# A change to a kernel

A Trainium2 kernel in Tile. Each change is traced through the code before it is run; then its result is given, and at the end why.

## The inputs

From the reference program:

~~~python
D_MODEL = 1024
BATCH = 1
SEQ = 256
DEPTH = 1
CHUNK = 64
Q_BLOCK = 2 * CHUNK
HEAD_DIM = 64
N_FOX_HEADS = 8
N_SB_HEADS = 8
FOX_WIDTH = N_FOX_HEADS * HEAD_DIM
SB_WIDTH = N_SB_HEADS * HEAD_DIM
MIX_WIDTH = FOX_WIDTH + SB_WIDTH
IN_COLS = 3 * FOX_WIDTH + N_FOX_HEADS + 3 * SB_WIDTH
PEER_HEADS = 8
PEER_N_KEYS = 128
PEER_N_EXPERTS = PEER_N_KEYS * PEER_N_KEYS
PEER_TOPK = 16
PEER_D_KEY = 256
PEER_HALF = PEER_D_KEY // 2
PEER_TOKEN_BLOCK = 128
N_MOD = 6
EPS = 1e-6
DEPTH_2 = 2
N_EVEN = (DEPTH_2 + 1) // 2
N_ODD = DEPTH_2 // 2
DIFF_HEADS = 4
DIFF_QK_DIM = 64
DIFF_V_DIM = 2 * DIFF_QK_DIM
ATTN_Q_BLOCK = 128
MOBA_HEADS = 4
MOBA_HEAD_DIM = 128
MOBA_BLOCK = 256
MOBA_TOPK = 3
MOBA_Q_CHUNK = 64
DIFF_QK_W = DIFF_HEADS * 2 * DIFF_QK_DIM
DIFF_V_W = DIFF_HEADS * DIFF_V_DIM
MOBA_W = MOBA_HEADS * MOBA_HEAD_DIM
HY_IN_W = 2 * DIFF_QK_W + DIFF_V_W + 3 * MOBA_W
HY_MIX_W = DIFF_V_W + MOBA_W
GLA_HEADS = 4
GLA_K_W = D_MODEL // 2
GLA_V_W = D_MODEL
GLA_GATE_RANK = 16
def setup_inputs(seed=0):
    out = dict(first_inputs(seed))
    for name, value in second_inputs(seed + 1).items():
        if name != "x":
            out[name + "_2"] = value
    return out
def setup_inputs(seed=0):
    import zlib
    import numpy as np
    out = dict(_drawn_inputs(seed))
    spreads = {}
    factors = {'diff_lambda_2': 4.63, 'diff_subln_2': 8.0, 'gla_b_gate_2': 8.0, 'gla_norm_2': 8.0}
    for name, (base, spread) in spreads.items():
        noise = np.random.default_rng([zlib.crc32(name.encode()), seed]).standard_normal(out[name].shape)
        drawn = base * np.exp(spread * noise) if base else spread * noise
        out[name] = jnp.asarray(drawn.astype(out[name].dtype))
    for name, factor in factors.items():
        out[name] = (out[name] * factor).astype(out[name].dtype)
    return out
~~~

## The kernel

This version passes the check below. Parts that the changes do not touch are left out, as marked.

~~~python
import math
from contextlib import ExitStack
import concourse.bass as bass
from concourse import act_sets
from concourse import mybir
F32 = mybir.dt.float32
F32R = mybir.dt.float32r
BF16 = mybir.dt.bfloat16
U32 = mybir.dt.uint32
U8 = mybir.dt.uint8
AF = mybir.ActivationFunctionType
ALU = mybir.AluOpType
AX = mybir.AxisListType
P = 128
T = 256
D = 1024
KD = 8
NEG = -1e30
ALPHA = 4 ** 0.25
# ... lines 20 to 26 stand in the diff
HD = 64
LATE = [None, None] + ["wx"] * 4
NBIG = 10
EXP_LN = [s.name for s in act_sets.SETS].index("natural_log_exp_and_others")
_COLS = [("c", 8), ("b_ada", 48), ("g_mix", 8), ("g_ffn", 8), ("g_fox", 1), ("g_sb", 1), ("b_f", 1),
         ("b_gate", 4), ("gla_norm", 2), ("subln", 1), ("mg", 16), ("mb", 16), ("fg", 16), ("fb", 16), ("g_fin", 8)]
_CO = {}
# ... lines 34 to 38 left out
_CC = [("ident", 128), ("foxm", 128), ("sbm", 128), ("negu", 128), ("ones", 128), ("nones", 128),
# ... lines 40 to 43 left out
    _KO[_n] = (_o, _w)
    _o += _w
NCONST = _o
LEVELS = [64, 32, 16, 8, 4, 2, 1, 0]
class Kern:
# ... lines 49 to 55 stand in the diff
        self.n += 1
        return f"{s}_{self.n}"
    def t(self, pool, shape, dt=F32, tag=None, bufs=None):
        return pool.tile(shape, dt, name=self.nm(tag), tag=tag, **({} if bufs is None else {"bufs": bufs}))
    def pa(self):
# ... lines 61 to 68 left out
    def col(self, name, j=0, w=1):
        o, _ = _CO[name]
        return self.cols[:, o + j:o + j + w]
    def cst(self, name):
        o, w = _KO[name]
        return self.const[:, o:o + w]
    def load(self, src):
        raw = self.t(self.pw, [P, 1024], F32, "raw", bufs=4)
        self.loaded = self.nc.sync.dma_start(raw, src)
        return raw
# ... lines 79 to 88 stand in the diff
        else:
# ... lines 90 to 110 stand in the diff
               for k in range(KD)]
        self.last = ins[-1]
        return ins
    def rows(self, acc, W, XT, tb, first, last, halves=(0, 1)):
        mm = self.nc.tensor.matmul
        xh = XT[0][:, tb * P:(tb + 1) * P]
        xl = XT[1][:, tb * P:(tb + 1) * P]
        ops = [(xh, W[0]), (xh, W[1]), (xl, W[0])]
        ins = []
        for i, (x, w) in enumerate(ops):
            for hf in halves:
                ins.append(mm(acc[hf], x, w[:, hf * 512:(hf + 1) * 512], start=first and i == 0, stop=last and i == 2))
        return ins
    def rows_exact(self, acc, W, x, first, last):
        for hf in range(2):
            self.nc.tensor.matmul(acc[hf], x, W[:, hf * 512:(hf + 1) * 512], start=first, stop=last)
    def modulate(self, X, blocks, a, b, back):
        nc = self.nc
        for g in range(0, KD, 4):
            tp = self.pg()
            for j in range(4):
                nc.tensor.transpose(tp[:, j * P:(j + 1) * P], blocks[g + j], self.cst("ident"))
            for j in range(4):
                k, src = g + j, tp[:, j * P:(j + 1) * P]
                if j % 2:
                    nc.vector.tensor_scalar(X[:, k, :], src, a[:, k:k + 1], b[:, k:k + 1], op0=ALU.mult, op1=ALU.add)
                else:
                    nc.scalar.activation(X[:, k, :], src, AF.Identity, scale=a[:, k:k + 1], bias=b[:, k:k + 1])
        for g in range(0, KD, 4):
            tp = self.pg()
            for j in range(4):
                nc.tensor.transpose(tp[:, j * P:(j + 1) * P], X[:, g + j, :], self.cst("ident"))
            nc.scalar.copy(back[:, g * P:(g + 4) * P], tp)
    def accumulate(self, num, stag, W, X, done, early=0, pin=6, prev=lambda n, tb: ()):
        acc = [[self.pacc() for _ in range(2)] for _ in range(2)]
        held, begun = [], []
        for n in range(num):
            x = X(n)
            l = n - (num - stag)
            w = W(n, l if l >= 0 else None)
# ... lines 151 to 154 left out
            self.after(front[0], prev(n, 0))
            begun += front
            if early and n == early - 1:
                self.after(begun[6], self.turned)
            if early - 1 <= n < num - stag:
                for n, w, x in held:
                    self.after(self.rows(acc[1], w, x, 1, n == 0, n == num - 1)[0], prev(n, 1))
                held = []
        self.turned, self.front = [], front[-1]
        if done:
            done(0, acc[0])
        for hf in range(2):
            for j, (n, w, x) in enumerate(held):
                mm = self.rows(acc[1], w, x, 1, n == 0, n == num - 1, (hf,))[0]
                self.after(mm, prev(n, 1))
                if hf and j == pin:
                    self.after(mm, self.turned)
# ... lines 172 to 190 stand in the diff
            for tb in range(2):
                ts = slice(tb * P, (tb + 1) * P)
                for b, W in held:
                    for k in range(2):
                        xh, xl = X[0][:, 2 * b + k, ts], X[1][:, 2 * b + k, ts]
                        begun.append(mm(acc[tb], xh, W[0][:, k, :], start=b + k == 0, stop=False))
                        begun.append(mm(acc[tb], xh, W[1][:, k, :], start=False, stop=False))
                        begun.append(mm(acc[tb], xl, W[0][:, k, :], start=False, stop=b == 3 and k == 1))
            held = []
        self.after(begun[8], self.turned)
        for tb in range(2):
            put(tb, acc[tb])
    def rsqrt(self, v, n, r=None):
# ... lines 204 to 211 left out
        if r is not None:
# ... lines 213 to 215 left out
        nc.vector.scalar_tensor_tensor(out, t, 1.5, z, op0=ALU.add, op1=ALU.mult)
        return out
    def xtiles(self):
        return (self.t(self.px, [P, KD, T], F32R, "xh"), self.t(self.px, [P, KD, T], F32R, "xl"))
    def transpose_split(self, X, blocks, tb, ks, a, b=None):
        nc = self.nc
        hi, lo = X
        ts = slice(tb * P, (tb + 1) * P)
        for g in range(0, len(ks), 4):
            tp = self.pg()
            for j in range(g, min(g + 4, len(ks))):
                self.turned.append(nc.tensor.transpose(tp[:, (j - g) * P:(j - g + 1) * P], blocks[j], self.cst("ident")))
            n = min(4, len(ks) - g)
            f = self.t(self.ps, [P, 4, P], F32, "xf", bufs=2)
            for j in range(n):
                k = ks[g + j]
                src = tp[:, j * P:(j + 1) * P]
# ... lines 233 to 242 left out
            kk = slice(ks[g], ks[g] + st * (n - 1) + 1, st)
# ... lines 244 to 249 left out
    def cut(self, x):
        return [x[:, k * P:(k + 1) * P] for k in range(KD)]
    def exp_ln_tables(self, prev):
        nc = self.nc
        load = nc.scalar.add_instruction(mybir.InstLoadActFuncSet(
            name=nc.get_next_instruction_name(), ins=[], outs=[], act_func_set_id=EXP_LN))
        self.after(load, prev)
    def after(self, ins, prev):
        for p in prev:
            self.tc.add_manual_dep(ins.ins, p.ins.name, mybir.DependencyInfo(
                mybir.DependencyClass.NoSync, mybir.DependencyReason.DATA), reason="order")
    def rms_rows(self, x, eps, out):
# ... lines 262 to 266 left out
        nc.vector.tensor_scalar(v, ss, 1.0 / D, eps, op0=ALU.mult, op1=ALU.add)
        r = self.rsqrt(v, 1)
        nc.vector.tensor_scalar(out, x, r, None, op0=ALU.mult)
    def bcast_row(self, src):
        b = self.t(self.pq, [P, D], F32, "bc", bufs=2)
        self.nc.sync.dma_start(b, src.to_broadcast([P, D]))
        return b
    def run(self, upto=99):
        nc, tc = self.nc, self.tc
        PS = bass.MemoryType.PSUM
        with ExitStack() as es:
# ... lines 278 to 284 left out
            self.psg = pool("psg", 2, space=PS)
            self.psc = pool("psc", 4, space=PS)
            self.pd = pool("pd", 1, space=bass.MemoryType.DRAM)
            self.setup()
# ... lines 289 to 295 stand in the diff
                for n, phase in enumerate((self.hybrid, lambda: self.ffn(0), self.gla, lambda: self.ffn(1))):
                    if upto < 3 + n:
                        return
                    with tc.tile_pool(name=f"p{n}", bufs=1) as self.pe:
                        phase()
    def setup(self):
        nc, A = self.nc, self.A
# ... lines 303 to 307 left out
        for tb in range(2):
# ... lines 309 to 314 left out
    def mod_steps(self, j, acc):
        nc = self.nc
        for k, w in enumerate(self.pairs(self.A["w_ada"][j // 5])):
            if k == 0:
                nc.vector.tensor_scalar(acc, w, self.cs[:, k:k + 1], None, op0=ALU.mult)
            else:
                nc.vector.scalar_tensor_tensor(acc, w, self.cs[:, k:k + 1], acc, op0=ALU.mult, op1=ALU.add)
# ... lines 322 to 325 left out
    def mod_affine(self, g, a, b):
        nc = self.nc
        for n, o in ((0, b), (1, a)):
            m = self.t(self.ps, [P, 8], F32, "m8")
            for k, w in enumerate(self.pairs(self.A["w_ada_t"][1, :, n])):
                self.mod_dot(w, m[:, k:k + 1])
                if k < KD - 1:
# ... lines 333 to 340 left out
    def mod_bcast_steps(self, j, out, acc):
        nc = self.nc
        nc.sync.dma_start(out, self.A["b_ada"][0:1, j * 1024:(j + 1) * 1024].to_broadcast([P, D]))
        for k, _ in enumerate(self.mod_steps(j, acc)):
            if k == KD - 1:
                for hf in range(2):
                    ps = self.pg()
                    nc.tensor.matmul(ps, self.cst("ones"), acc[:, hf * 512:(hf + 1) * 512], start=True, stop=True)
                    nc.vector.tensor_tensor(out[:, hf * 512:(hf + 1) * 512], ps, out[:, hf * 512:(hf + 1) * 512], ALU.add)
            yield
    def first_block(self, es):
        nc, tc, A = self.nc, self.tc, self.A
        mixing = self.tc.tile_pool(name="pe", bufs=1, side="right")
        self.pe = self.ph = mixing.__enter__()
        self.nh = 2
        self.cs = self.t(self.pc, [P, 8], F32, "cs")
        self.cb = self.t(self.po, [P, D], F32, "xt", bufs=2)
        silu = nc.scalar.activation(self.cs, self.col("c", 0, 8), AF.Silu)
        self.exp_ln_tables([silu])
        for hf in range(2):
            ps = self.pacc()
            for r in range(4):
                nc.tensor.matmul(ps[:, r * P:(r + 1) * P], self.cs[:, 4 * hf + r:4 * hf + r + 1].to_broadcast([P, P]),
                                 self.cst("ident"), start=True, stop=True)
            nc.vector.tensor_copy(self.cb[:, hf * 512:(hf + 1) * 512], ps)
        xn = []
        for tb in range(2):
            o = self.t(self.pe, [P, D], F32, "gt") if tb else self.t(self.po, [P, D], F32, "xn")
            self.rms_rows(self.x[tb], 1e-6, o)
            xn.append(o)
        nc.vector.tensor_copy(self.identb, self.cst("ident"))
        nc.vector.tensor_copy(self.foxmb, self.cst("foxm"))
        nc.vector.tensor_copy(self.sbmb, self.cst("sbm"))
        xT = self.t(self.pe, [P, KD, T], F32, "V")
        for tb in range(2):
            for g in range(0, KD, 4):
                tp = self.pacc()
                for j in range(4):
                    nc.tensor.transpose(tp[:, j * P:(j + 1) * P], xn[tb][:, (g + j) * P:(g + j + 1) * P], self.cst("ident"))
                (nc.vector.tensor_copy if g else nc.scalar.copy)(xT[:, g:g + 4, tb * P:(tb + 1) * P],
                                                                 tp.rearrange("p (k t) -> p k t", k=4))
        X = self.xtiles()
        vacc = [[self.pacc() for _ in range(2)] for _ in range(2)]
        quad = [self.pa(), self.pa()]
        sc1 = self.t(self.pe, [P, 8], F32, "sc1")
        nc.vector.tensor_scalar(sc1, self.col("b_ada", 8, 8), 1.0, None, op0=ALU.add)
# ... lines 387 to 394 stand in the diff
            nc.vector.tensor_tensor(ab[:, 0:1], mp[:, 0:1], self.col("b_ada", k), ALU.add)
            nc.vector.scalar_tensor_tensor(ab[:, 1:2], mp[:, 1:2], sc1[:, k:k + 1], self.col("g_mix", k),
                                           op0=ALU.add, op1=ALU.mult)
            f = self.t(self.po, [P, T], F32, "w1", bufs=NW1)
# ... lines 399 to 402 left out
            if k % 2 == 0:
                qw = [w.rearrange("p (k q n) -> p k q n", k=2, q=4) for w in self.wblock(A["w_in_q"][k // 2])]
            for q in range(4):
# ... lines 406 to 408 left out
                kw = dict(skip_group_check=True)
                mm(out, L[0], xk[0], start=k == 0 and q % 2 == 0, stop=False, **kw)
                mm(out, L[0], xk[1], start=False, stop=False, **kw)
                mm(out, L[1], xk[0], start=False, stop=k == KD - 1, **kw)
            W = self.load(A["w_in_v"][k])
            for tb in range(2):
                self.rows_exact(vacc[tb], W, f[:, tb * P:(tb + 1) * P], k == 0, k == KD - 1)
        def ft(i):
            ps = self.pa()
            self.feat(ps[:, :T], A["w_in_f"][i], X)
            return ps[:, :T]
        def qtile(ps):
            qs = [self.t(self.pe, [P, 2, P], F32, f"q{tb}", bufs=(8 if tb else 3)) for tb in range(2)]
            for tb in range(2):
                for j in range(2):
                    nc.scalar.mul(qs[tb][:, j, :], ps[:, tb * P:(tb + 1) * P], self.cst("qm")[:, j:j + 1])
            return qs
        def ktile(ps):
            k = self.t(self.pe, [P, T], F32, "kt", bufs=8)
            nc.scalar.copy(k, ps)
            return k
        z = self.t(self.pe, [16, T], F32, "fz")
        nc.vector.tensor_scalar(z, quad[0][0:16, :T], self.col("b_f")[0:16], None, op0=ALU.add)
# ... lines 432 to 445 left out
        V = self.t(self.pe, [P, 2, D], F32, "V")
        for tb in range(2):
            for hf in range(2):
                (nc.vector.tensor_copy if hf else nc.scalar.copy)(V[:, tb, hf * 512:(hf + 1) * 512], vacc[tb][hf])
        V = [V[:, 0], V[:, 1]]
        a2, b2 = (self.t(self.pc, [P, 8], F32, n) for n in ("a2", "b2"))
        gt1 = self.t(self.pe, [P, D], F32, "gt")
        def mods():
            yield from self.mod_affine("g_ffn", a2, b2)
            yield from self.mod_bcast_steps(2, gt1, self.t(self.po, [P, D], F32, "xn"))
        def unit(i, tb, Y, pool, tpool):
# ... lines 457 to 463 left out
            self.mix_norm(i, o[:, :256], S, Y)
            yield
        order = [0, 4, 1, 5, 2, 6, 3, 7]
        def out_proj(tb, Y):
            acc = [self.pacc() for _ in range(2)]
            ws = self.pairs(A["w_out"]) if tb == 0 else (self.load(A["w_out"][n]) for n in range(KD))
            for n, (k, W) in enumerate(zip(order, ws)):
                self.rows_exact(acc, W, Y[:, k, :], n == 0, n == KD - 1)
            x = self.x[tb]
            y = self.t(self.po, [P, D], F32, "xn")
            for hf in range(2):
                sl = slice(hf * 512, (hf + 1) * 512)
                nc.vector.tensor_tensor(y[:, sl], acc[hf], gt1[:, sl], ALU.mult)
                nc.vector.tensor_tensor(x[:, sl], y[:, sl], x[:, sl], ALU.add)
            o = self.t(self.po, [P, D], F32, "xn")
            self.rms_rows(x, 1e-6, o)
            if tb == 0:
                self.X2 = self.t(self.px, [P, 2, KD, P], F32, "xh")
# ... lines 482 to 497 stand in the diff
        X2 = [out_proj(0, Y0), None]
        self.xt = xt
        qt = {}
        def query(tb, g):
# ... lines 502 to 520 stand in the diff
            for i in range(4):
                yield from unit(i, 1, Y1, self.pa, self.pacc)
            X2[1] = out_proj(1, Y1)
            mixing.__exit__(None, None, None)
            self.ph = es.enter_context(tc.tile_pool(name="ph", bufs=1, side="right", reuse_waits="tile"))
# ... lines 526 to 531 left out
        def done(tb, acc):
            x = self.x[tb]
            y = self.t(self.po, [P, D], F32, "xn")
            for hf in range(2):
                sl = slice(hf * 512, (hf + 1) * 512)
                nc.vector.tensor_tensor(y[:, sl], acc[hf], gt2[:, sl], ALU.mult)
                nc.vector.tensor_tensor(y[:, sl], y[:, sl], x[:, sl], ALU.add)
            self.rms_rows(y, 1e-6, x)
            self.transpose_split(self.X3, self.cut(x), tb, range(KD), lambda k: self.col("g_fin", k))
# ... lines 541 to 543 left out
        rest, routed, acc, self.slot = second(), {}, {}, 0
        self.pex = None
        self.turned = []
        query(0, 0)
        for n in range(2):
            for _ in route(n):
                pass
        gt2 = self.t(self.po, [P, D], F32, "gt2")
        gate = self.mod_bcast_steps(5, gt2, self.t(self.po, [P, D], F32, "ex", bufs=NEX))
        for _ in range(KD - 1):
            next(gate)
        for g in range(1, 4):
            query(0, g)
        next(gate)
        for n in range(16):
            tb, h = divmod(n, 8)
            if h == 0:
                acc[tb] = [self.pacc() for _ in range(2)]
            nxt = route(n + 2) if n < 14 else iter(())
            for step, _ in enumerate(self.experts(tb, *routed.pop(n), acc[tb], h == 0, h == 7)):
                if step % PACE[0] == PACE[1]:
                    next(rest, None)
                next(nxt, None)
            for _ in nxt:
                pass
            if h == 7:
                if tb == 0:
                    self.turned = []
                    self.X3 = self.xtiles()
# ... lines 573 to 578 stand in the diff
        per = lambda t: t.rearrange("p (h d) -> p h d", h=4)
        m = self.t(self.pe, [P, 256], F32, "mix", bufs=2)
        nc.scalar.activation(m, o, AF.Square)
        ss = self.t(self.ps, [P, 8], F32, "hss")[:, :4]
        nc.vector.tensor_reduce(ss, per(m), AX.X, ALU.add)
        v = self.t(self.ps, [P, 8], F32, "hv")[:, :4]
        nc.vector.scalar_tensor_tensor(v, S, 1e-6, S, op0=ALU.mult, op1=ALU.mult)
        nc.vector.scalar_tensor_tensor(v, ss, 1.0 / HD, v, op0=ALU.mult, op1=ALU.add)
        f = self.rsqrt(v, 4)
        nc.vector.tensor_tensor(per(m), per(o), f.unsqueeze(2).to_broadcast([P, 4, HD]), ALU.mult)
        tp = self.pg()
        for kind in range(2):
            nc.tensor.transpose(tp[:, kind * P:(kind + 1) * P], m[:, kind * P:(kind + 1) * P], self.cst("ident"))
        for kind, gain in enumerate((self.col("g_fox"), self.col("g_sb"))):
            k, src = i + 4 * kind, tp[:, kind * P:(kind + 1) * P]
            nc.scalar.mul(Y[:, k, :], src, gain)
    def pair_av(self, o, c, p, V, c0, tb, first):
        for kb in range(tb + 1):
            ins = self.nc.tensor.matmul(o[:, c:c + HD], p[:, kb * P:(kb + 1) * P], V[kb][:, c0:c0 + HD], start=not first,
                                        stop=kb == tb, skip_group_check=True)
            self.after(ins, first)
            first = first or [ins]
        return first
    def fox_pair(self, i, tb, q, k, V, F2, o, S, pool, tpool, first):
        nc = self.nc
        mm = nc.tensor.matmul
        kw = dict(skip_group_check=True)
        Fq, Fk = F2
        w, ts = (tb + 1) * P, slice(tb * P, (tb + 1) * P)
        L = pool()
        for j in range(2):
            h, c = 2 * i + j, j * w
            F = self.t(self.pe, [16, T], F32, "Fh", bufs=2)
            nc.scalar.mul(F[:, :w], Fk[:, :w], self.cst("e8")[0:16, h:h + 1])
            mm(L[:, c:c + w], q[:, j, :], k[:, :w], start=j == 0, stop=False, **kw)
            mm(L[:, c:c + w], Fq[:, ts], F[:, :w], start=False, stop=False, **kw)
            mm(L[:, c + tb * P:c + w], self.identb, self.foxmb, start=False, stop=True, **kw)
# ... lines 616 to 621 left out
        tp = tpool()
        for n in range(2 * (tb + 1)):
            nc.tensor.transpose(tp[:, n * P:(n + 1) * P], p[:, n * P:(n + 1) * P], self.cst("ident"))
# ... lines 625 to 628 left out
    def sb_pair(self, i, tb, q, k, V, F2, o, S, pool, tpool, first):
        nc = self.nc
        mm = nc.tensor.matmul
        kw = dict(skip_group_check=True)
# ... lines 633 to 654 left out
    def head_norm(self, o, eps, out, r=None):
        nc = self.nc
        _, a, h, dh = o.shape
        nh = a * h
# ... lines 659 to 683 left out
    def probs_t(self, p, pool=None):
        nc = self.nc
        tp = (pool or self.pg)()
        for i in range(3):
            nc.tensor.transpose(tp[:, i * P:(i + 1) * P], p[:, i * P:(i + 1) * P], self.cst("ident"))
# ... lines 689 to 691 left out
    def av(self, o, pt, V, c0, w, c, step, first):
        mm = self.nc.tensor.matmul
        kw = dict(skip_group_check=True)
# ... lines 695 to 707 left out
    def top16(self, src, vals, idx):
        nc = self.nc
        w = self.t(self.po, [P, 256], F32, "w1", bufs=NW1)[:, :src.shape[1]]
        nc.vector.max(vals[:, 0:8], src)
        nc.vector.max_index(idx[:, 0:8], vals[:, 0:8], src)
        nc.vector.match_replace(w, vals[:, 0:8], src, NEG)
        nc.vector.max(vals[:, 8:16], w)
        nc.vector.max_index(idx[:, 8:16], vals[:, 8:16], w)
    def route(self, h, q, routed, n):
        nc = self.nc
        keys = self.t(self.po, [P, 256], F32, "keys", bufs=2)
        nc.sync.dma_start(keys, self.A["keys"][:, h * 256:(h + 1) * 256])
        ps = self.pg()
        for p in range(2):
            self.scores = nc.tensor.matmul(ps[:, p * P:(p + 1) * P], q[p], keys[:, p * P:(p + 1) * P], start=True, stop=True)
        sc = self.t(self.po, [P, 256], F32, "w1", bufs=NW1)
        nc.scalar.copy(sc, ps[:, 0:256])
        hv = self.t(self.po, [P, 2, 16], F32, "hv2", bufs=2)
        hx = self.t(self.po, [P, 2, 16], U32, "hx", bufs=2)
# ... lines 727 to 730 left out
        cand = self.t(self.po, [P, 16, 16], F32, "w1", bufs=NW1)
        nc.vector.tensor_tensor(cand, hv[:, 0, :].unsqueeze(2).to_broadcast([P, 16, 16]),
                                hv[:, 1, :].unsqueeze(1).to_broadcast([P, 16, 16]), ALU.add)
        tv = self.t(self.po, [P, 16], F32, "tv", bufs=2)
        tp = self.t(self.po, [P, 16], U32, "tp", bufs=2)
        self.top16(cand.rearrange("p a b -> p (a b)"), tv, tp)
        yield
        pos = self.t(self.po, [P, 2, 16], U32, "pos", bufs=2)
        nc.vector.tensor_scalar(pos[:, 0, :], tp, 4, None, op0=ALU.logical_shift_right)
        nc.vector.tensor_scalar(pos[:, 1, :], tp, 15, None, op0=ALU.bitwise_and)
        io = self.cst("iota16")
        I = self.t(self.po, [P, 2, 16], F32, "I", bufs=2)
        for p in range(2):
            m = self.t(self.po, [P, 16, 16], F32, "w1", bufs=NW1)
            nc.vector.tensor_tensor(m, io.unsqueeze(1).to_broadcast([P, 16, 16]),
                                    pos[:, p, :].unsqueeze(2).to_broadcast([P, 16, 16]), ALU.is_equal)
# ... lines 747 to 755 stand in the diff
        nc.scalar.activation(gate, tv, AF.Exp, bias=nm, accum_out=s)
        nc.vector.reciprocal(s, s)
        nc.vector.tensor_scalar(gate, gate, s, None, op0=ALU.mult)
        routed[n] = ids, gate
    def experts(self, tb, ids, gate, acc, first, last):
        nc = self.nc
        for j0 in range(0, 16, GQ):
            yield
            d = self.t(self.po, [P, GQ], F32, "d", bufs=4)
            rows = []
            for j in range(GQ):
                self.slot += 1
                own = self.pex is None or self.slot % (NEX + NEX2) < NEX
                r = self.t(self.po if own else self.pex, [P, 2 * D], F32, "ex", bufs=NEX if own else NEX2)
                nc.gpsimd.indirect_dma_start(out=r, out_offset=None, in_=self.A["ex"],
                                             in_offset=bass.IndirectOffsetOnAxis(ap=ids[:, j0 + j:j0 + j + 1], axis=0))
# ... lines 772 to 775 left out
            a = self.t(self.po, [P, GQ], F32, "ga", bufs=4)
            nc.scalar.activation(a, d, AF.Gelu)
            nc.vector.tensor_tensor(a, a, gate[:, j0:j0 + GQ], ALU.mult)
            for j in range(GQ):
                dg = self.t(self.po, [P, P], F32, "dg", bufs=NDG)
                self.dg = nc.scalar.mul(dg, self.cst("ident"), a[:, j:j + 1])
                for hf in range(2):
                    nc.tensor.matmul(acc[hf], dg, rows[j][:, D + hf * 512:D + (hf + 1) * 512],
                                     start=first and j0 + j == 0, stop=last and j0 + j == 15)
    def residual_norm(self, n, l, final=False):
# ... lines 786 to 789 left out
        X = None if final else self.xtiles()
        gc, bc = ("mg", "mb") if n == 0 else ("fg", "fb")
        def done(tb, acc):
# ... lines 793 to 795 left out
            for hf in range(2):
                sl = slice(hf * 512, (hf + 1) * 512)
                nc.vector.scalar_tensor_tensor(y[:, sl], x[:, sl], ALPHA, acc[hf], op0=ALU.mult, op1=ALU.add)
                nc.vector.bn_stats(st[:, hf, :], y[:, sl])
# ... lines 800 to 802 left out
            nc.vector.tensor_scalar(v, mv[:, 1:2], 1e-5, None, op0=ALU.add)
            if final:
                for hf in range(2):
                    sl = slice(hf * 512, (hf + 1) * 512)
                    nc.vector.scalar_tensor_tensor(y[:, sl], y[:, sl], mv[:, 0:1], g[:, sl], op0=ALU.subtract, op1=ALU.mult)
                r = self.rsqrt(v, 1)
                for hf in range(2):
                    sl = slice(hf * 512, (hf + 1) * 512)
                    nc.vector.scalar_tensor_tensor(y[:, sl], y[:, sl], r, b[:, sl], op0=ALU.mult, op1=ALU.add)
                    nc.sync.dma_start(self.A["out"][0, tb * P:(tb + 1) * P, sl], y[:, sl])
                return
            r = self.rsqrt(v, 1)
            nc.vector.tensor_scalar(y, y, mv[:, 0:1], r, op0=ALU.subtract, op1=ALU.mult)
# ... lines 816 to 823 stand in the diff
    def values(self, srcs, X):
        nc = self.nc
        acc = self.token_major(srcs, X, early=3)
        V = []
        for tb in range(2):
            v = self.t(self.pe, [P, D], F32, "V", bufs=2)
            for hf in range(2):
                (nc.vector.tensor_copy if hf else nc.scalar.copy)(v[:, hf * 512:(hf + 1) * 512], acc[tb][hf])
            V.append(v)
        return V
    def rope(self, n, X, tab):
        nc = self.nc
        ps = self.pa()
        for r in range(2):
            self.feat(ps[:, r * T:(r + 1) * T], self.A["hy_f"][n + r], X)
        src = ps.rearrange("p (r t) -> p r t", r=2)
        cs = self.t(self.pe, [P, 2, 2, T], F32, "big", bufs=NBIG)
        for s in range(2):
# ... lines 842 to 849 stand in the diff
        L = pool()
        kw = dict(skip_group_check=True)
        q, k = q[p0:p0 + w], k[p0:p0 + w]
        for r in range(2):
            mm(L[:, 0:128], q[:, r, 0:128], k[:, r, 0:128], start=r == 0, stop=False, **kw)
            mm(L[:, 128:384], q[:, r, 128:256], k[:, r, :], start=False, stop=False, **kw)
        self.masked = self.causal_mask(L)
        return L
    def hybrid(self):
        nc, A = self.nc, self.A
        X = self.X3
# ... lines 861 to 867 stand in the diff
        nc.sync.dma_start(tab.rearrange("p a t -> p (a t)"), A["rope"])
        lm = self.t(self.pe, [P, 4, 64], F32, "lam")
        nc.sync.dma_start(lm.rearrange("p a t -> p (a t)"), A["lam"].to_broadcast([P, 256]))
        pr = self.t(self.pe, [P, 2, 64], F32, "lamp")
# ... lines 872 to 874 left out
        nc.vector.tensor_reduce(ls, pr, AX.X, ALU.add)
        nc.scalar.activation(ls, ls, AF.Exp)
        lam = self.t(self.pe, [P, 1], F32, "lam1")
        nc.vector.scalar_tensor_tensor(lam, ls[:, 0:1], 0.8 - 0.6 * math.exp(0.0), ls[:, 1:2], op0=ALU.add, op1=ALU.subtract)
        td, tm = (tab[:, 0, :], tab[:, 1, :]), (tab[:, 2, :], tab[:, 3, :])
        V = self.values([A["hy_v"][kk] for kk in range(KD)], X)
        Y = [self.t(self.pe, [P, KD, T], F32R, f"y{n}") for n in range(2)]
        sub = self.t(self.pe, [P, 1], F32, "sub8")
        nc.vector.tensor_scalar(sub, self.col("subln"), 1.0 - (0.8 - 0.6 * math.exp(0.0)), None, op0=ALU.mult)
        one = self.cst("ones")[:, 0:1]
        outs, made = [A["hy_out"][k * P:(k + 1) * P, :] for k in range(KD)], {}
        def split(*kk):
            made.update((k, self.wblock(outs[k], tag="wx")) for k in kk)
        for n in range(2):
            if n:
                split(4, 5)
# ... lines 891 to 898 left out
            for tb in range(2):
                self.transpose_split(Y, [m[:, tb, 0, :], m[:, tb, 1, :]], tb, [2 * n, 2 * n + 1], lambda k: sub)
        for n in range(2):
            if n == 0:
                split(6, 7)
# ... lines 904 to 917 left out
        self.X4, done = self.residual_norm(0, 0)
        turned, masked = self.turned[-1], self.masked
        self.token_major(outs, Y, LATE, done, made=made,
                         prev=lambda n, tb: {'.': [], 'B': [masked], 'D': [av], 'E': [turned], 'F': [self.front] if tb and n > 1 else []}['..BBBB....DEFF..'[8 * tb + n]])
    def diff_head(self, h, q, k, V, lam, od, first):
        nc = self.nc
        ps, rs = [], []
# ... lines 925 to 937 left out
    def ffn(self, l):
        nc, A = self.nc, self.A
        X = self.X4
        NF, STAG = 32, 8
        def up(f):
# ... lines 943 to 948 left out
            hi = self.t(self.pe, [P, T], F32R, "fh", bufs=STAG + 2)
            lo = self.t(self.pe, [P, T], F32R, "fl2", bufs=STAG + 2)
            nc.scalar.copy(hi, s)
            nc.vector.tensor_sub(lo, s, hi.bitcast(F32))
            return hi, lo
        h4 = [self.t(self.pe, [P, 4, T], F32R, f"h{n}") for n in range(2)]
        def put(tb, ps):
# ... lines 956 to 958 left out
            tp = self.pg()
            for j in range(4):
                nc.tensor.transpose(tp[:, j * P:(j + 1) * P], r[:, j, :], self.cst("ident"))
            src = tp.rearrange("p (f t) -> p f t", f=4)
            hi, lo = (t[:, :, tb * P:(tb + 1) * P] for t in h4)
            nc.scalar.copy(hi, src)
            nc.vector.tensor_sub(lo, src, hi.bitcast(F32))
        self.head(A[f"w1h_{l}"], X, put)
        ahead = [(h4[0][:, j, :], h4[1][:, j, :]) for j in range(4)]
        made = [4]
        def h(f):
            if f == 3:
                self.run_late()
            while made[0] < (NF if f >= NF - STAG - 1 else max(f + 2, 6)):
                ahead.append(up(made[0]))
                made[0] += 1
            return ahead[f]
        def W(f, late):
            return self.wblock(A[f"w2_{l}"][f], tag=None if late is None else ("wx", "wy")[late % 2])
        self.X4, done = self.residual_norm(1, l, final=l == 1)
        self.accumulate(NF, STAG, W, h, done, pin=0)
    def gla(self):
        nc, A = self.nc, self.A
        mm = nc.tensor.matmul
        X = self.X4
        keep = lambda: self.t(self.pe, [P, 8, P], F32, "keep", bufs=6)
        temp = lambda: self.t(self.pe, [P, 8, P], F32, "temp", bufs=3)
        flat = lambda t: t.rearrange("p a b -> p (a b)")
# ... lines 987 to 993 stand in the diff
        kx = [keep(), keep()]
        qx = [self.t(self.pe, [P, 8, 64], F32, "qx", bufs=2) for _ in range(2)]
        on = temp()
        nc.gpsimd.memset(on, 1.0)
# ... lines 998 to 1000 left out
        V = self.values([A["gla_v"][kk] for kk in range(KD)], X)
        def ft(n):
            ps = self.pa()
            self.feat(ps[:, :T], A["gla_f"][n], X)
            return ps
        lr = self.t(self.pe, [P, T], F32, "ge", bufs=2)[0:16]
        nc.scalar.copy(lr, ft(0)[0:16, :T])
# ... lines 1008 to 1017 left out
        nc.vector.scalar_tensor_tensor(z, z, 0.0, l, op0=ALU.min, op1=ALU.subtract)
        nc.vector.tensor_tensor_scan(flat(b), flat(on), flat(z), 0.0, ALU.mult, ALU.add)
        for n in range(4):
            nc.scalar.copy(flat(k[:, 2 * n:2 * n + 2, :]), ft(5 + n)[:, :T])
        self.run_late()
        Y = [self.t(self.pe, [P, KD, T], F32R, f"y{n}") for n in range(2)]
        gate = [self.t(self.pq, [P, 4, T], F32, "y", bufs=2) for _ in range(2)]
        def gates(kk, prev=()):
            ps = self.pa()
            self.after(self.feat(ps[:, :T], A["gla_r"][kk], X)[0], prev)
# ... lines 1028 to 1031 left out
            nc.vector.scalar_tensor_tensor(e, ps[:, :T], 0.0, e, op0=ALU.min, op1=ALU.subtract)
            nc.scalar.activation(e, e, AF.Exp)
            nc.vector.scalar_tensor_tensor(gate[kk // 4][:, kk % 4, :], ps[:, :T], self.col("gla_norm", kk % 2), e,
                                           op0=ALU.mult, op1=ALU.mult)
        outs, made = [A["gla_out"][kk * P:(kk + 1) * P, :] for kk in range(KD)], {}
        for n, s in enumerate(LEVELS):
            if s:
                E = temp()
# ... lines 1040 to 1047 stand in the diff
                nc.vector.tensor_tensor(v(K)[:, :, 0, :], v(k)[:, :, 0, :], v(E)[:, :, 0, :], ALU.mult)
            else:
                Q, K = q, k
            for hf in range(2):
                ps = self.pg()
                w = 64 if s else P
                for u in range(4):
                    mm(ps[:, u * w:(u + 1) * w], K[:, 4 * hf + u, :], Q[:, 4 * hf + u, :], start=True, stop=True)
                late = lambda t: t.rearrange("p u (c r s) -> p u c r s", r=2, s=s)[:, :, :, 1, :] if s else t
                src = ps[:, :4 * w].rearrange("p (u t) -> p u t", u=4)
                nc.vector.copy_predicated(late(att[:, 4 * hf:4 * hf + 4, :]),
                                          late(masks[:, n:n + 1, :]).to_broadcast([P, 4] + ([w // s, s] if s else [w])),
                                          src.rearrange("p u (c s) -> p u c s", s=s) if s else src)
# ... lines 1061 to 1072 stand in the diff
        nc.vector.tensor_tensor(e4[:, :, 1, :], e4[:, :, 1, :], q4[:, :, 1, :], ALU.mult)
        ps = self.pacc()
        for h in range(4):
            mm(ps[:, h * P:(h + 1) * P], e4[:, h, 0, :], e4[:, h, 1, :], start=True, stop=True)
        cross = self.t(self.pe, [P, 512], F32, "cross")
        nc.scalar.copy(cross, ps)
        mixed, avs = {}, []
        for pr in range(2):
            for tb in range(2):
                o = self.pacc()
                for hh in range(2):
                    h = 2 * pr + hh
                    sl = o[:, hh * 256:(hh + 1) * 256]
                    vs = slice(h * 256, (h + 1) * 256)
# ... lines 1087 to 1093 left out
        for pr in range(2):
            if pr:
                for kk in range(4, 8):
                    gates(kk, [avs[{6: 3, 7: 3}[kk]]] if kk in {6: 3, 7: 3} else ())
            for tb in range(2):
                m = mixed[pr, tb]
                tp = self.pg()
                ks = slice(4 * pr, 4 * pr + 4)
                ts = slice(tb * P, (tb + 1) * P)
                for j in range(4):
                    nc.tensor.transpose(tp[:, j * P:(j + 1) * P], m[:, j * P:(j + 1) * P], self.cst("ident"))
                f = self.t(self.ps, [P, 4, P], F32, "xf", bufs=2)
                nc.vector.tensor_tensor(f, tp.rearrange("p (k t) -> p k t", k=4), gate[pr][:, :, ts], ALU.mult)
# ... lines 1107 to 1113 stand in the diff
    c = np.zeros((P, NCONST), np.float32)
    def put(name, v):
        o, w = _KO[name]
        c[:, o:o + w] = v
    put("ident", np.eye(P))
    put("foxm", np.where(i[None, :] <= i[:, None], 0.0, NEG))
    put("sbm", np.where(i[:, None] < i[None, :], 0.0, NEG))
    put("negu", np.where(i[:, None] >= i[None, :], -1.0, 0.0))
    put("ones", 1.0)
    put("nones", -1.0)
    put("iota16", np.arange(16, dtype=np.float32)[None, :])
    e8 = np.zeros((P, 8), np.float32)
    e8[:16] = np.tile(np.eye(8), (2, 1))
    put("e8", e8)
# ... lines 1128 to 1131 left out
    put("low", low)
    put("qm", 0.125 * (i[:, None] // 64 == np.arange(2)[None, :]))
    masks = np.zeros((P, len(LEVELS), P), np.float32)
    for n, s in enumerate(LEVELS):
# ... lines 1136 to 1140 left out
        masks[:, n, :] = m
# ... lines 1142 to 1147 left out
    return {"const": c, "masks": masks.reshape(P, -1), "rope": np.ascontiguousarray(tables, dtype=np.float32)}
def _layout(i):
# ... lines 1150 to 1155 left out
    def feat(w):
        n = w.shape[1] // P
        return np.ascontiguousarray(w.reshape(KD, P, n, P).transpose(2, 1, 0, 3)).reshape(n, P, KD * P)
# ... lines 1159 to 1174 left out
    ada = i["w_ada"][0]
# ... lines 1176 to 1182 left out
    order = []
# ... lines 1184 to 1202 left out
    order = []
# ... lines 1204 to 1243 left out
~~~

## The check

Each version is built for the chip and then run in the instruction-level simulator with its race detector on. The run must end, and the outputs must be finite and agree with the reference within bounds. A version can fail by a data race, a semaphore race, a deadlock, NaN or inf, wrong values, a read of memory that it has not written, or a refusal by the build. The simulator fills memory that was never written with NaN and refuses most reads of bytes that still belong to an earlier tile. Tile gives a tile its slot at its first write; tiles of one tag take their slots in the order in which the code first writes them, while other ready work may be reordered; a deadlock over slots is found when the kernel is built. The race detector takes semaphore waits and drains, with what follows from them, as order. Queue order serves between TensorE's matmuls and transposes, except in the row-tile case below; on another engine it does not order a compute instruction's write after an earlier compute instruction's read, whatever the distance. It also counts as data races, when nothing orders them, two engines on one PSUM bank and 32-partition quadrant, reads included; two matmuls from different row tiles of one tiling mode into one bank and quadrant; and two Pool instructions in which different Q7 cores both read or both write the same 16 partitions, the cores being counted from each operand's start partition. A wait on an engine's compute instruction covers its earlier compute instructions. Most reads of SBUF or PSUM bytes last written under another tensor's name are refused, padding included.

## Change 1, to the kernel above

~~~diff
--- before.py
+++ after.py
@@ -20,7 +20,7 @@
 NEX = 7
 NEX2 = 4
 GQ = 2
-PACE = (3, 1)
+PACE = (2, 1)
 NW1 = 4
 NDG = 6
 NATT = 4
@@ -49,7 +49,7 @@
     def __init__(self, nc, tc, A):
         self.nc, self.tc, self.A = nc, tc, A
         self.n = 0
-        self.rr, self.share = 0, 1 << 30
+        self.loaded = None
         self.turned = []
         self.late = []
     def nm(self, s):
@@ -79,10 +79,12 @@
     def pairs(self, src):
         for n in range(0, src.shape[0], 2):
             w = self.t(self.po, [P, 2, 1024], F32, "ex", bufs=NEX)
-            self.nc.sync.dma_start(w, src[n:n + 2].rearrange("n p d -> p n d"))
+            ins = self.nc.sync.dma_start(w, src[n:n + 2].rearrange("n p d -> p n d"))
+            if self.loaded:
+                self.after(ins, [self.loaded])
             yield w[:, 0]
             yield w[:, 1]
-    def split(self, raw, lo_eng=None, tag=None, bufs=8):
+    def split(self, raw, tag=None, bufs=8):
         nc = self.nc
         if tag:
             hi, lo = (self.t(self.pq if tag == "wx" else self.pe, [P, 1024], F32R, tag, bufs=bufs) for _ in range(2))
@@ -90,21 +92,18 @@
             hi = self.t(self.ph, [P, 1024], F32R, "wh", bufs=self.nh)
             lo = self.t(self.ph, [P, 1024], F32R, "wl", bufs=self.nh)
         nc.scalar.copy(hi, raw)
-        if lo_eng is None:
-            self.rr += 1
-            lo_eng = nc.gpsimd if self.rr % self.share == 0 else nc.vector
-        lo_eng.tensor_sub(lo, raw, hi.bitcast(F32))
+        nc.vector.tensor_sub(lo, raw, hi.bitcast(F32))
         return hi, lo
-    def wblock(self, src, lo_eng=None, tag=None, bufs=8):
-        return self.split(self.load(src), lo_eng, tag, bufs)
+    def wblock(self, src, tag=None, bufs=8):
+        return self.split(self.load(src), tag, bufs)
     def mm3(self, out, L, R, start, stop):
         mm = self.nc.tensor.matmul
         ins = mm(out, L[0], R[0], start=start, stop=False)
         mm(out, L[0], R[1], start=False, stop=False)
         mm(out, L[1], R[0], start=False, stop=stop)
         return ins
-    def feat(self, out, src, X, lo_eng=None):
-        hi, lo = self.wblock(src, lo_eng)
+    def feat(self, out, src, X):
+        hi, lo = self.wblock(src)
         hv = hi.rearrange("p (k n) -> p k n", k=KD)
         lv = lo.rearrange("p (k n) -> p k n", k=KD)
         ins = [self.mm3(out, (hv[:, k, :], lv[:, k, :]), (X[0][:, k, :], X[1][:, k, :]), k == 0, k == KD - 1)
@@ -172,19 +171,19 @@
         if done:
             done(1, acc[1])
         return acc
-    def token_major(self, srcs, X, tags=(), done=None, order=None, lo_eng=None, made={}, **kw):
+    def token_major(self, srcs, X, tags=(), done=None, order=None, made={}, **kw):
         order = order or list(range(len(srcs)))
         def W(n, l):
             if n in made:
                 return made[n]
-            return self.wblock(srcs[order[n]], lo_eng, None if l is None else tags[l])
+            return self.wblock(srcs[order[n]], None if l is None else tags[l])
         return self.accumulate(len(srcs), len(tags), W, lambda n: (X[0][:, order[n], :], X[1][:, order[n], :]), done, **kw)
-    def head(self, src, X, put, lo_eng=None):
+    def head(self, src, X, put):
         mm = self.nc.tensor.matmul
         acc = [self.pacc() for _ in range(2)]
         held, begun = [], []
         for b in range(4):
-            W = [w.rearrange("p (k n) -> p k n", k=2) for w in self.wblock(src[b], lo_eng)]
+            W = [w.rearrange("p (k n) -> p k n", k=2) for w in self.wblock(src[b])]
             held.append((b, W))
             if b < 2:
                 continue
@@ -289,7 +288,7 @@
             with tc.tile_pool(name="po", bufs=1) as self.po:
                 self.pq = self.po
                 self.first_block(es)
-            self.share, self.nh = 3, 3
+            self.nh = 3
             if upto < 3:
                 return
             with tc.tile_pool(name="pq", bufs=1) as self.pq:
@@ -387,8 +386,8 @@
         ada = [w for k in range(2) for w in self.pairs(A["w_ada_t"][0, k])]
         for k in range(KD):
             mp = self.t(self.ps, [P, 2], F32, "m2", bufs=3)
-            if k > 1:
-                ada += list(self.pairs(A["w_ada_t"][0, k]))
+            if 1 <= k < KD - 1:
+                ada += list(self.pairs(A["w_ada_t"][0, k + 1]))
             for n in range(2):
                 self.mod_dot(ada[2 * k + n], mp[:, n:n + 1])
             ab = self.t(self.pe, [P, 2], F32, "ab", bufs=3)
@@ -482,16 +481,20 @@
             X2 = self.X2[:, tb]
             self.modulate(X2, self.cut(o), a2, b2, xt[tb])
             return X2
-        steps, ahead = mods(), [0, 8, 8, 8]
+        steps = mods()
+        def ahead(n):
+            for _ in range(n):
+                next(steps, None)
         Y0 = self.t(self.po, [P, KD, P], F32, "xt", bufs=2)
         for i in range(4):
             if i:
                 heads[i, 0] = [qtile(ft(4 * i - 3)), ktile(ft(4 * i - 2))]
+                ahead(4)
                 heads[i, 1] = [qtile(ft(4 * i - 1)), ktile(ft(4 * i))]
+                ahead(4)
             else:
                 heads[i, 1] = [sq0, ktile(ft(0))]
-            for _ in range(ahead[i]):
-                next(steps)
+                ahead(4)
             for _ in unit(i, 0, Y0, self.pacc, self.pacc):
                 pass
         xt = [self.t(self.po, [P, D], F32, "xt", bufs=2) for _ in range(2)]
@@ -502,19 +505,21 @@
             ps = self.pa()
             blocks = A["w_query"][4 * g:4 * g + 4]
             ws = self.pairs(blocks) if tb == 0 and g else (self.load(blocks[b]) for b in range(4))
-            for b in range(4):
-                W = next(ws).rearrange("p (k n) -> p k n", k=2)
-                for k in range(2):
-                    m = nc.tensor.matmul(ps, X2[tb][:, 2 * b + k, :], W[:, k, :], start=b + k == 0, stop=b == 3 and k == 1)
-                    if tb == 0 and g and b + k == 0:
+            W = [w.rearrange("p (k n) -> p k n", k=2) for w in ws]
+            for hf in ((slice(0, 256), slice(256, 512)) if tb == g == 0 else (slice(0, 512),)):
+                for k in range(KD):
+                    m = nc.tensor.matmul(ps[:, hf], X2[tb][:, k, :], W[k // 2][:, k % 2, hf], start=k == 0 and hf.start == 0,
+                                         stop=k == KD - 1, skip_group_check=True)
+                    if tb == 0 and g and k == 0:
                         self.after(m, [self.scores])
             r = self.t(self.po, [P, 4, P], F32, "qr")
-            nc.scalar.copy(r, ps.rearrange("p (f n) -> p f n", f=4))
             tp = self.pg()
-            for j in range(4):
-                nc.tensor.transpose(tp[:, j * P:(j + 1) * P], r[:, j, :], self.cst("ident"))
             q = self.t(self.po, [P, 4, P], F32, "qt", bufs=5)
-            nc.scalar.copy(q, tp.rearrange("p (f t) -> p f t", f=4))
+            for f in ((slice(0, 2), slice(2, 4)) if tb == g == 0 else (slice(0, 4),)):
+                nc.scalar.copy(r[:, f], ps.rearrange("p (f n) -> p f n", f=4)[:, f])
+                for j in range(f.start, f.stop):
+                    nc.tensor.transpose(tp[:, j * P:(j + 1) * P], r[:, j, :], self.cst("ident"))
+                nc.scalar.copy(q[:, f], tp.rearrange("p (f t) -> p f t", f=4)[:, f])
             qt[tb, g] = q
         def second():
             Y1 = self.t(self.px, [P, KD, P], F32, "xl")
@@ -573,6 +578,7 @@
                 else:
                     self.exp_ln_tables([self.dg])
                 done(tb, acc[tb])
+                self.turned = []
         self.ring.__exit__(None, None, None)
     def mix_norm(self, i, o, S, Y):
         nc = self.nc
@@ -747,9 +753,9 @@
             nc.vector.tensor_tensor(m, m, hx[:, p, :].unsqueeze(1).to_broadcast([P, 16, 16]), ALU.mult)
             nc.vector.tensor_reduce(I[:, p, :], m, AX.X, ALU.add)
             yield
-        ids = self.t(self.po, [P, 16], U32, "ids", bufs=4)
+        ids = self.t(self.po, [P, 16], U32, "ids", bufs=3)
         nc.vector.scalar_tensor_tensor(ids, I[:, 0, :], 128.0, I[:, 1, :], op0=ALU.mult, op1=ALU.add)
-        gate = self.t(self.po, [P, 16], F32, "gate", bufs=4)
+        gate = self.t(self.po, [P, 16], F32, "gate", bufs=3)
         nm = self.t(self.po, [P, 1], F32, "gneg", bufs=2)
         nc.vector.tensor_scalar(nm, tv[:, 0:1], -1.0, None, op0=ALU.mult)
         s = self.t(self.po, [P, 1], F32, "gsum", bufs=2)
@@ -816,8 +822,8 @@
             self.transpose_split(X, self.cut(y), tb, range(KD), lambda k: self.col(gc, 8 * l + k),
                                  lambda k: self.col(bc, 8 * l + k))
             def affine():
-                nc.gpsimd.tensor_tensor(x, y, g, ALU.mult)
-                nc.gpsimd.tensor_tensor(x, x, b, ALU.add)
+                nc.vector.tensor_tensor(x, y, g, ALU.mult)
+                nc.vector.tensor_tensor(x, x, b, ALU.add)
                 self.tap(("d_xm" if n == 0 else "d_xf") + str(l), lambda o: o[tb * P:(tb + 1) * P, :], x)
             self.late.append(affine)
         return X, done
@@ -842,8 +848,8 @@
             nc.vector.tensor_tensor(cs[:, s], src, tab[s].unsqueeze(1).to_broadcast([P, 2, T]), ALU.mult)
         c, s = cs[:, 0], cs[:, 1]
         o = self.t(self.pe, [P, 2, T], F32, "big", bufs=NBIG)
-        nc.gpsimd.tensor_tensor(o[:, 0, :], c[:, 0, :], s[:, 1, :], ALU.subtract)
-        nc.gpsimd.tensor_tensor(o[:, 1, :], c[:, 1, :], s[:, 0, :], ALU.add)
+        nc.vector.tensor_tensor(o[:, 0, :], c[:, 0, :], s[:, 1, :], ALU.subtract)
+        nc.vector.tensor_tensor(o[:, 1, :], c[:, 1, :], s[:, 0, :], ALU.add)
         return o
     def rope_logits(self, q, k, p0, w, pool):
         mm = self.nc.tensor.matmul
@@ -861,7 +867,7 @@
         gf = self.bcast_row(A["g_final"])
         def scale_x():
             for tb in range(2):
-                nc.gpsimd.tensor_tensor(self.x[tb], self.x[tb], gf, ALU.mult)
+                nc.vector.tensor_tensor(self.x[tb], self.x[tb], gf, ALU.mult)
                 self.tap("d_x2", lambda o: o[tb * P:(tb + 1) * P, :], self.x[tb])
         self.late.append(scale_x)
         tab = self.t(self.pe, [P, 4, T], F32, "big", bufs=NBIG)
@@ -987,7 +993,7 @@
         masks = self.t(self.pe, [P, 8, P], U8, "masks")
         mf = temp()
         nc.sync.dma_start(flat(mf), A["masks"])
-        nc.gpsimd.tensor_copy(masks, mf)
+        nc.vector.tensor_copy(masks, mf)
         gup = self.t(self.pe, [16, 512], F32, "gup")
         nc.sync.dma_start(gup, A["gla_up"])
         b, q, k, att = keep(), keep(), keep(), keep()
@@ -1040,8 +1046,8 @@
                 v = lambda t: flat(t).rearrange("p (c r s) -> p c r s", r=2, s=s)
                 nb = 1024 // (2 * s)
                 mid = v(b)[:, :, 0, s - 1:s].to_broadcast([P, nb, s])
-                nc.gpsimd.tensor_tensor(v(E)[:, :, 0, :], mid, v(b)[:, :, 0, :], ALU.subtract)
-                nc.gpsimd.tensor_tensor(v(E)[:, :, 1, :], v(b)[:, :, 1, :], mid, ALU.subtract)
+                nc.vector.tensor_tensor(v(E)[:, :, 0, :], mid, v(b)[:, :, 0, :], ALU.subtract)
+                nc.vector.tensor_tensor(v(E)[:, :, 1, :], v(b)[:, :, 1, :], mid, ALU.subtract)
                 nc.scalar.activation(E, E, AF.Exp, scale=1.0 / 16.0)
                 Q, K = qx[n % 2], kx[n % 2]
                 nc.vector.tensor_tensor(flat(Q).rearrange("p (c s) -> p c s", s=s), v(q)[:, :, 1, :], v(E)[:, :, 1, :], ALU.mult)
@@ -1061,12 +1067,12 @@
             if n % 2:
                 gates(n // 2)
             for kk in {6: (4, 5), 7: (6, 7)}.get(n, ()):
-                made[kk] = self.wblock(outs[kk], None if kk % 2 else nc.gpsimd, "wx")
+                made[kk] = self.wblock(outs[kk], None, "wx")
         E = temp()
         b4 = b.rearrange("p (h r) t -> p h r t", r=2)
         e4 = E.rearrange("p (h r) t -> p h r t", r=2)
-        nc.gpsimd.tensor_tensor(e4[:, :, 0, :], b4[:, :, 0, P - 1:P].to_broadcast([P, 4, P]), b4[:, :, 0, :], ALU.subtract)
-        nc.gpsimd.tensor_copy(e4[:, :, 1, :], b4[:, :, 1, :])
+        nc.vector.tensor_tensor(e4[:, :, 0, :], b4[:, :, 0, P - 1:P].to_broadcast([P, 4, P]), b4[:, :, 0, :], ALU.subtract)
+        nc.vector.tensor_copy(e4[:, :, 1, :], b4[:, :, 1, :])
         nc.scalar.activation(E, E, AF.Exp, scale=1.0 / 16.0)
         q4, k4 = (t.rearrange("p (h r) t -> p h r t", r=2) for t in (q, k))
         nc.vector.tensor_tensor(e4[:, :, 0, :], e4[:, :, 0, :], k4[:, :, 0, :], ALU.mult)
@@ -1107,7 +1113,7 @@
                 nc.scalar.copy(Y[0][:, ks, ts], f)
                 nc.vector.tensor_sub(Y[1][:, ks, ts], f, Y[0][:, ks, ts].bitcast(F32))
         self.X4, done = self.residual_norm(0, 1)
-        self.token_major(outs, Y, LATE, done, lo_eng=nc.gpsimd, made=made)
+        self.token_major(outs, Y, LATE, done, made=made)
 def _constants():
     import numpy as np
     i = np.arange(P)
~~~

### Trace

1. The hunks in order.
- `PACE` goes to (2, 1): this sets how often `rest` advances.
- `self.rr` and `self.share` go; `self.loaded = None` is added.
- `pairs` adds an order edge from the last raw load to each "ex" DMA.
- `split`, `wblock`, `feat`, `token_major` and `head` lose the parameter `lo_eng`; the low half is always on VectorE.
- `self.nh = 3` stays; only `share` goes.
- The `ada` prefetch runs one k earlier.
- `mods` is advanced through `ahead(4)`.
- `query` collects four W first, and for tb = g = 0 splits the columns in halves of one PSUM bank.
- `self.turned = []` is added after `done`.
- `ids` and `gate` go from 4 to 3 slots.
- Pool elementwise work moves to VectorE: affine, rope, scale_x, masks, the E tiles.
- In `gla`, `made[kk] = self.wblock(outs[kk], None, "wx")`, and `token_major` loses `lo_eng`.

2. PACE. `experts` yields 16 / GQ = 8 times a head. `step % 3 == 1` is met at steps 1, 4, 7; `step % 2 == 1` at 1, 3, 5, 7. So `rest` gets 4 advances a head, 32 before n = 8 instead of 24. Can a "qt" tile (5 slots) be asked for too early? (1,1) takes the slot of (0,0), whose routes 0 and 1 are traced before the loop. The later ones depend on the yields of `second`, partly left out; nothing printed shows a problem.

3. `pairs`. `if self.loaded: self.after(ins, [self.loaded])` points from an instruction already traced to a new one. Both DMAs are issued from sync. For its slot the raw load waits on readers of older raw tiles, traced earlier, so no backward edge arises.

4. `ada`. The list starts with k = 0 and 1, that is 4 entries. At k = 1 the pair of 2 is added, at k = 6 that of 7, and `1 <= k < 7` stops there. `ada[2 * k + n]` at k = 7 is entry 15 of 16. Every index is present.

5. `ahead`. At i = 0 it gives 4, at i = 1, 2, 3 it gives 8 each, in all 28; the old list gave 24 with a bare `next`, so at least 24 steps exist. `next(steps, None)` tolerates the end. All 24 earlier steps are still taken before `out_proj(0, Y0)`. That closes.

6. `query`. Four loads of tag "raw" with `bufs=4` are alive at once, which fits exactly; `pairs` yields four entries from two "ex" tiles of seven. For halves: the first matmul, k = 0 and `hf.start == 0`, has start and clears the bits of the whole bank; columns 256:512 then start with clear bits, so the first write overwrites and the rest add. The Trainium skill's PSUM page states this behaviour for disjoint columns. For r: the copies of `f` 0:2 and 2:4 precede their transposes, and q is written by halves from the tp columns already transposed. Every byte is written before it is read.

7. `ids`, `gate` with 3 slots. During experts of n, routed n and n + 1 exist and `route(n + 2)` writes the third. At n = 1, route(3) takes the slot of 0, whose readers are all traced. Three suffice.

8. Pool to VectorE. In `affine`, rope and E, inputs and outputs are SBUF tiles starting at partition 0, one quadrant; dtypes are fp32, and `masks` is a U8 write in SBUF. Tile supplies the waits. `self.turned = []` after `done` is a list read again only after `transpose_split` appends in `hybrid`, which it does before `self.turned[-1]`.

9. Signatures. The new one is `def wblock(self, src, tag=None, bufs=8)`. Other callers: `self.wblock(outs[k], tag="wx")`, `self.wblock(A[...], tag=...)`, `self.wblock(srcs[order[n]], None if l is None else tags[l])`, `self.wblock(src[b])`, `self.wblock(src)` and `self.wblock(A["w_in_q"][k // 2])` all bind properly. In `gla` the call is `self.wblock(outs[kk], None, "wx")`: three positionals. Which parameter gets "wx"? `tag` gets None and `bufs` gets "wx". Then `split(raw, None, "wx")`: `if tag:` is false, so the else branch allocates `hi` as "wh" and `lo` as "wl" in `self.ph` with `bufs=self.nh`. The string is never used, so no type error appears.

10. What this does to slots. `self.nh = 3` is in force in `gla`, so "wh" has three slots. At n = 6: made[4] and made[5] take two. At n = 7: `gates(3)` runs `feat`, takes the third and releases it after its matmuls. Then made[6] takes the third. made[7] needs a fourth, so it waits for one of made[4], made[5] and made[6] to be released.

11. When is made[4] released, and likewise made[5] and made[6]? Its only readers are matmuls of `token_major(outs, Y, LATE, ...)`, through `if n in made: return made[n]`. Can those run before made[7] is written? They read Y, whose upper half needs `gate[1]` from `gates(4)` to `gates(7)`, and each of those allocates a new "wh" tile after made[7]. They also add into an acc whose start is n = 0, and W(0) is a "wh" tile first written after made[7] as well. Tiles of one tag are first written in code order. So made[7] waits for the readers of made[4], made[5] or made[6], all of these readers wait for gates(4) and W(0), and those wait behind made[7]. The cycle is closed.

12. Could reordering escape it? Other ready work may move, but the first writes within "wh" may not, and the data dependency of the readers on Y and acc holds on every schedule. Before the change the third argument was the tag, so the four lay in "wx" of `pq` with 8 slots and "wh" stayed free for the gates.

13. Weighing. Steps 2 to 8 show nothing that fails on the printed lines. Steps 9 to 11 give a slot cycle certain on every schedule, found while the build allocates slots and before any simulation. The forecast is a deadlock over the "wh"/"wl" slots in `gla`.

Verdict before the run: it deadlocks (chance of passing: 3 in 100).

### Result

The version deadlocked.

~~~text
DeadlockException: Deadlock detected!
Tile bc_2753_10583 (needed by I-10584, InstDMACopy from kernel.py::271) is waiting for a slot of tag 'bc' of pool 'pq' (bufs=2); all of that tag's slots are held by bc_2691_10267, bc_2692_10269.
Tile wh_2630_9986 (needed by I-9988, InstTensorCopy from kernel.py::94) is waiting for a slot of tag 'wh' of pool 'ph' (bufs=3); all of that tag's slots are held by wh_2614_9918, wh_2617_9924, wh_2627_9980.
Tile raw_2683_10212 (needed by I-10213, InstDMACopy from kernel.py::77) is waiting for a slot of tag 'raw' of pool 'pw' (bufs=4); all of that tag's slots are held by raw_2629_9984, raw_2668_10098, raw_2673_10136, raw_2678_10174.
If the tiles on a line above must be live at the same time, raise bufs= for their tag or give some of them another tag.
  line 1246, in kernel: with _tile.TileContext(nc, schedule_with_timeline_sim=True) as tc:
~~~

## Trying a fix

Step 9 found the misplaced "wx". The message confirms steps 10 and 11: tag 'wh' of pool 'ph' has bufs=3, all held, and wh_2630_9986 waits. By the code's order two holders are likely made[4] and made[5]. The 'raw' and 'bc' lines are likely queues behind it. The other printed `wblock` calls bind properly.

~~~diff
--- before.py
+++ after.py
@@ -1068,5 +1068,5 @@
                 gates(n // 2)
             for kk in {6: (4, 5), 7: (6, 7)}.get(n, ()):
-                made[kk] = self.wblock(outs[kk], None, "wx")
+                made[kk] = self.wblock(outs[kk], "wx")
         E = temp()
         b4 = b.rearrange("p (h r) t -> p h r t", r=2)
~~~

With "wx" bound to `tag` and `bufs` at its default 8, the four early blocks take eight "wx" tiles of `pq`, as before the change, and the gates keep the three "wh" slots. The "wx" tag is already in use at that size, so no space is added. What remains is a second fault hidden by the deadlock, since the simulation never ran: the moved Pool work, the `query` halves or the new order edges in `pairs`. Chance of passing: 88 in 100.

The patched version passed the check.

The run confirms the rebinding: the build got past slot allocation, and the forecast's hidden second fault did not appear. The patch cures the fault for the check and gives up no part of the change. It was not run on a chip. That "raw" and "bc" merely queue behind "wh" stays likely, since their release rests in part on left-out lines. No other printed `wblock` call needs mending, and no other hunk was tested alone.

## Why change 1 failed

The rule that decides is slot allocation: tiles of one tag share its `bufs` slots and take them in the order of their first writes, as the check's description says. A tile kept for readers that need later tiles of the same tag can therefore block itself when the slots run out.

Before the change the third positional of `wblock` was the tag, so the kept blocks stayed out of the working "wh" and "wl" slots.

On a chip. The build stops while the instructions are being ordered, so no program exists and nothing reaches a chip.

The trace in hindsight. The verdict was right. Steps 9 to 11 decide it.

Step 11 is false in "Its only readers are matmuls of `token_major`": `nc.vector.tensor_sub(lo, raw, hi.bitcast(F32))` also reads `hi`. The cycle stands without it.

Step 8 is false in "read again only after `transpose_split` appends in `hybrid`": `values` runs earlier and reaches `self.after(begun[6], self.turned)` in `accumulate` through `early=3`. The list is empty there, so nothing breaks.

Step 2 rested in part on left-out lines. The patched version keeps that edit and passes, so the check accepts it.

To carry over. When a parameter is removed from the middle of a signature, rebind every positional call argument by argument. Where one decides a tag, count the slots of the tag it now falls into.
